# A change to a kernel

A Trainium2 kernel in raw Bass. Each change is traced through the code before it is run; then its result is given, and at the end why.

## The inputs

From the reference program:

~~~python
D_MODEL = 1024
BATCH = 1
SEQ = 256
DEPTH = 1
D_MIX = D_MODEL
D_A = D_MIX // 2
D_B = D_MIX - D_A
HEAD_CH = 64
N_HEADS_A = D_A // HEAD_CH
N_HEADS_B = D_B // HEAD_CH
CONV_A_WIDTH = 3
CONV_B_WIDTH = 31
D_IN = 3 * D_A + 2 * D_B
N_GROUPS = 4
EXPERTS_PER_GROUP = 8
N_EXPERTS = N_GROUPS * EXPERTS_PER_GROUP
TOP_K_IN_GROUP = 2
D_EXPERT = D_MODEL // 2
EPS = 1e-6
DEPTH_2 = 2
GRID_W = 64
Q_BLOCK = 128
ROPE_THETA = 10000.0
GQA_HEADS = 8
GQA_KV_HEADS = 2
GQA_GROUP = GQA_HEADS // GQA_KV_HEADS
GQA_HEAD_DIM = 64
GQA_WIDTH = GQA_HEADS * GQA_HEAD_DIM
GQA_KV_WIDTH = GQA_KV_HEADS * GQA_HEAD_DIM
MLA_HEADS = 8
MLA_Q_RANK = 256
MLA_KV_RANK = 128
MLA_NOPE_DIM = 64
MLA_ROPE_DIM = 32
MLA_V_DIM = 64
MLA_QK_DIM = MLA_NOPE_DIM + MLA_ROPE_DIM
MLA_WIDTH = MLA_HEADS * MLA_V_DIM
MIX_WIDTH = GQA_WIDTH + MLA_WIDTH
IN_SIZES = (GQA_WIDTH, GQA_KV_WIDTH, GQA_KV_WIDTH, MLA_Q_RANK, MLA_KV_RANK + MLA_ROPE_DIM)
IN_WIDTH = sum(IN_SIZES)
MEM_TOKENS = 256
MEM_HEADS = 4
def setup_inputs(seed=0):
    out = dict(first_inputs(seed))
    for name, value in second_inputs(seed + 1).items():
        if name != "x":
            out[name + "_2"] = value
    return out
def setup_inputs(seed=0):
    import zlib
    import numpy as np
    out = dict(_drawn_inputs(seed))
    spreads = {}
    factors = {'beta_a': 3.158,
     'norm_ffn_g': 2.953,
     'b_route_group': 8.0,
     'b_route_expert': 3.645,
     'gqa_q_norm_2': 6.07,
     'gqa_k_norm_2': 6.473,
     'mla_q_norm_2': 5.341,
     'mla_kv_norm_2': 3.224,
     'out_norm_gqa_2': 3.647,
     'out_norm_mla_2': 3.206,
     'ln_mem_2': 8.0,
     'ln_mem_kv_2': 8.0,
     'ln_ffn_2': 4.186,
     'ln_final_2': 2.788}
    for name, (base, spread) in spreads.items():
        noise = np.random.default_rng([zlib.crc32(name.encode()), seed]).standard_normal(out[name].shape)
        drawn = base * np.exp(spread * noise) if base else spread * noise
        out[name] = __import__('jax').numpy.asarray(drawn.astype(out[name].dtype))
    for name, factor in factors.items():
        out[name] = (out[name] * factor).astype(out[name].dtype)
    return out
~~~

## The kernel

This version passes the check below. Parts that the changes do not touch are left out, as marked.

~~~python
from contextlib import ExitStack, contextmanager
import numpy as np
import concourse.bass as bass
from concourse import mybir
F32 = mybir.dt.float32
U32 = mybir.dt.uint32
I32 = mybir.dt.int32
ALU = mybir.AluOpType
ACT = mybir.ActivationFunctionType
AX = mybir.AxisListType
P = 128
T = 256
TT = T // P
D = 1024
KD = D // P
EPS = 1e-6
BANK = 512
RING = 7
SLOT = 4096
DA = 512
CA = DA // P
TAPS_A, TAPS_B = 3, 31
PAD_A, PAD_B = TAPS_A // 2, TAPS_B // 2
GROUPS, PER_GROUP = 4, 8
E1 = GROUPS * PER_GROUP
C1 = 64
FF = 512
KF = FF // P
L2 = 2
HQ, HKV, HD = 8, 2, 64
HEADS_QK = HQ + HKV
Q_RANK, KV_RANK, NOPE, ROPE, VD = 256, 128, 64, 32, 64
QK = NOPE + ROPE
IN2 = HQ * HD + 2 * HKV * HD + Q_RANK + KV_RANK + ROPE
OFF_V = HEADS_QK * HD
OFF_QLAT = OFF_V + HKV * HD
OFF_KV = OFF_QLAT + Q_RANK
OFF_KR = OFF_KV + KV_RANK
MH, MD = 4, 128
E2 = 16
C2 = 2 * T // E2
GRID_W = 64
_COLS = {}
# ... lines 44 to 49 left out
N_CONST = _at
def shape_constants():
    c = np.zeros((P, N_CONST), np.float32)
    def put(name, value):
        a, b = _COLS[name]
        c[:, a:b] = value
# ... lines 56 to 71 left out
class Engine:
    def __init__(self, ops, sem):
        self.ops, self.sem, self.count, self.passed = ops, sem, 0, {}
    def after(self, *steps):
        for step in steps:
            if step is None:
                continue
            sem, value = step
            if self.passed.get(id(sem), 0) < value:
                self.ops.wait_ge(sem, value)
                self.passed[id(sem)] = value
    def step(self, instruction):
        instruction.then_inc(self.sem, 1)
        self.count += 1
        return (self.sem, self.count)
def build(nc, a, out):
    top = ExitStack()
    with top:
        program(nc, a, out, top)
def program(nc, a, out, top):
    def sem(name):
        return top.enter_context(nc.semaphore(name))
    def sb(name, shape, stack=top, dtype=F32):
        return stack.enter_context(nc.sbuf_tensor(name, shape, dtype))
    PE = Engine(nc.tensor, sem("pe_steps"))
    V = Engine(nc.vector, sem("vector_steps"))
    A = Engine(nc.scalar, sem("scalar_steps"))
    G = Engine(nc.gpsimd, sem("gpsimd_steps"))
    SP = Engine(nc.sync, sem("sync_steps"))
    vec, act, pool = nc.vector, nc.scalar, nc.gpsimd
    psum = top.enter_context(nc.psum_tensor("psum", [P, 8, BANK], F32))
    bank_read = [None] * 8
    bank_turn = [0]
    def next_bank():
        b = bank_turn[0] % 8
        bank_turn[0] += 1
        assert bank_read[b] != "pending", "a bank is taken whose reader isn't queued yet"
        PE.after(*(bank_read[b] or ()))
        bank_read[b] = "pending"
        return b
    def bank_free(b, *steps):
        bank_read[b] = steps
    def mm(o, lhsT, rhs, start=True, stop=True):
        return nc.tensor.matmul(o, lhsT, rhs, start=start, stop=stop)
    ring = sb("weight_ring", [P, RING, SLOT])
    ring_sems = [sem(f"slot_loaded_{i}") for i in range(RING)]
    stream = []
    def kp(w, k):
        return w.rearrange("(k p) n -> p k n", k=k)
    def pk(w, k):
        return w.rearrange("(p k) n -> p k n", k=k)
# ... lines 123 to 125 left out
    for half in range(2):
        stream.append((("w_out", half), kp(a["w_out"][0], KD)[:, :, half * 512:(half + 1) * 512]))
    def expert_stream(tag, up, gate, down, n):
        for e in range(n + 1):
            if e < n:
                stream.append(((tag, "gate", e), pk(gate[e], KD)))
                stream.append(((tag, "up", e), pk(up[e], KD)))
            if e > 0:
                stream.append(((tag, "down", e - 1), kp(down[e - 1], KF)))
    expert_stream("moe0", a["w3"][0], a["w1"][0], a["w2"][0], E1)
    for l in range(L2):
# ... lines 137 to 139 left out
        stream.append((("in", l, 2), w2in[:, :, 1024:IN2]))
        stream.append((("q_b", l), kp(a["w_q_b_2"][l], 2)))
        stream.append((("kv_b", l), kp(a["w_kv_b_2"][l], 1)))
        for half in range(2):
            stream.append((("w_o", l, half), kp(a["w_o_2"][l], KD)[:, :, half * 512:(half + 1) * 512]))
        stream.append((("mem_k", l), pk(a["w_mem_kv_2"][l], KD)[:, :, 0:512]))
        stream.append((("mem_v", l), pk(a["w_mem_kv_2"][l], KD)[:, :, 512:1024]))
        stream.append((("mem_q", l), pk(a["w_mem_q_2"][l], KD)))
        stream.append((("mem_o", l), kp(a["w_mem_o_2"][l], MH)))
        expert_stream(f"moe{l + 1}", a["w_up_2"][l], a["w_gate_2"][l], a["w_down_2"][l], E2)
    sent, taken = [0], [0]
    def send_next(released=None):
        n = sent[0]
        if n == len(stream):
            return
        sent[0] += 1
        src = stream[n][1]
        rows, cols = src.shape[1], src.shape[2]
        dst = ring[:, n % RING, 0:rows * cols].rearrange("p (k n) -> p k n", k=rows)
        SP.after(released)
        nc.sync.dma_start(dst, src).then_inc(ring_sems[n % RING], 16)
    def take(name):
        n = taken[0]
        taken[0] += 1
        assert stream[n][0] == name, (stream[n][0], name)
        rows, cols = stream[n][1].shape[1:]
        PE.after((ring_sems[n % RING], 16 * (n // RING + 1)))
        return ring[:, n % RING, 0:rows * cols].rearrange("p (k n) -> p k n", k=rows)
    def release(step):
        send_next(step)
    const = sb("shape_constants", [P, N_CONST])
    x = sb("residual", [P, TT, D])
    D_GAINS = ["norm_mix_g", "norm_ffn_g", "ln_mix_2", "ln_mem_2", "ln_mem_kv_2", "ln_ffn_2"]
    gain_rows = [(n, l) for n in D_GAINS for l in range(a[n].shape[0])]
    gains = sb("width_gains", [P, len(gain_rows), KD])
    ROWS = ["conv_b_bias", "ln_b_g", "ln_b_b", "beta_a", "beta_b", "conv_a_w",
            "out_norm_gqa_2", "out_norm_mla_2", "mla_q_norm_2", "mla_kv_norm_2"]
    row_at, n_rows = {}, 0
    for n in ROWS:
        row_at[n] = n_rows
        n_rows += int(np.prod(a[n].shape)) // P
    channel = sb("channel_vectors", [P, n_rows])
    taps_b = sb("taps_b", [P, TAPS_B * CA])
    route_w = sb("route_weights", [P, KD, GROUPS + E1])
    router2 = sb("router_weights", [P, L2, KD, E2])
    route_bias = sb("route_bias", [P, GROUPS + E1])
    qk_gain = sb("qk_gain", [P, L2, 2, HD])
    minus_half = sb("minus_half", [P, 16])
    eps_col = sb("eps_column", [P, 1])
    xr = sb("normed_rows", [P, TT, KD, P])
    hT = sb("normed_columns", [P, KD, T])
    def leave_bank(on_scalar, b, ready, copies):
        eng = A if on_scalar else V
        eng.after(ready)
        for dst, src, g in copies:
            if on_scalar:
                last = act.activation(dst, src, ACT.Copy, **({} if g is None else {"scale": g}))
            elif g is None:
                last = vec.tensor_copy(dst, src)
            else:
                last = vec.tensor_scalar(dst, src, g, None, ALU.mult)
        step = eng.step(last)
        bank_free(b, step)
        return step
    stats = sb("norm_stats", [P, 3, TT])
    junk = sb("squares", [P, TT, D])
    s_x, s_const, s_gain, s_rows, s_small = (sem(n) for n in (
        "x_loaded", "constants_loaded", "gains_loaded", "rows_loaded", "small_loaded"))
    act.dma_start(x[:, :, :], a["x"][0].rearrange("(t p) d -> p t d", p=P)).then_inc(s_x, 16)
    act.dma_start(const[:, :], a["constants"]).then_inc(s_const, 16)
    for i, (n, l) in enumerate(gain_rows):
        act.dma_start(gains[:, i, :], a[n][l].rearrange("(p k) -> p k", k=KD)).then_inc(s_gain, 16)
    gains_in = (s_gain, 16 * len(gain_rows))
    for _ in range(RING):
        send_next()
    first = ExitStack()
    rows_in = sb("rows_in", [n_rows, P], first)
    taps_in = sb("taps_in", [TAPS_B * CA, P], first)
# ... lines 218 to 223 left out
    small = 0
    def small_load(dst, src):
        nonlocal small
        pool.dma_start(dst, src).then_inc(s_small, 16)
        small += 16
    small_load(route_w[:, :, 0:GROUPS], pk(a["w_route_group"][0], KD))
# ... lines 230 to 237 left out
    def cst(name):
        lo, hi = _COLS[name]
        return const[:, lo:hi]
    ident, ones, headones, before, iota = (cst(n) for n in ("ident", "ones", "headones", "before", "iota"))
# ... lines 242 to 244 left out
    for eng in (PE, V):
# ... lines 246 to 255 left out
    for eng in (V, A):
        eng.after(channel_in, gains_in, eps_set)
    def ch(name, i, n=1):
        return channel[:, row_at[name] + i:row_at[name] + i + n]
    def power(dst, src, n, ready):
        G.after(ready)
        return G.step(pool.tensor_tensor(dst, src, minus_half[:, 0:n], ALU.pow))
    def rms_rows(src, ready, width=D):
        V.after(ready)
        s0 = V.step(vec.tensor_tensor_reduce(junk[:, 0, 0:width], src[:, 0, :], src[:, 0, :], 1.0, 0.0,
                                             ALU.mult, ALU.add, stats[:, 0, 0:1]))
        A.after(ready)
        s1 = A.step(act.activation(junk[:, 1, 0:width], src[:, 1, :], ACT.Square,
                                   accum_out=stats[:, 0, 1:2]))
        V.after(s0, s1)
        m = V.step(vec.tensor_scalar(stats[:, 1, :], stats[:, 0, :], 1.0 / width, EPS, ALU.mult, ALU.add))
        return power(stats[:, 2, :], stats[:, 1, :], TT, m)
    def norm_columns(src, ready, gain, rows, columns, rows_free=()):
        r = rms_rows(src, ready)
        V.after(r, *rows_free)
        A.after(r, *rows_free)
        by_tile = [src[:, t, :].rearrange("p (q k) -> p k q", k=KD) for t in range(TT)]
        scaled = (V.step(vec.tensor_scalar(rows[:, 0], by_tile[0], stats[:, 2, 0:1], None, ALU.mult)),
                  A.step(act.activation(rows[:, 1], by_tile[1], ACT.Copy, scale=stats[:, 2, 1:2])))
        PE.after(*scaled)
        done = []
        for k2 in range(0, KD, 2):
            b = next_bank()
            for k in (k2, k2 + 1):
                for t in range(TT):
                    o = (k - k2) * T + t * P
                    last = nc.tensor.transpose(psum[:, b, o:o + P], rows[:, t, k, :], ident)
            done.append(leave_bank((k2 // 2) % 2, b, PE.step(last),
                                   [(columns[:, k, :], psum[:, b, (k - k2) * T:(k - k2 + 1) * T],
                                     gains[:, gain, k:k + 1]) for k in (k2, k2 + 1)]))
        return done[-2:]
    def add_product(lhs, n_k, take_half, ready):
        PE.after(*ready)
        for half in range(2):
# ... lines 295 to 310 left out
    gate = sb("gate_or_c", [P, CA, T], first)
# ... lines 312 to 321 left out
    def project_part(part):
        w = take(("w_in", part))
        got = []
        for c2 in range(0, CA, 2):
            b = next_bank()
            for c in (c2, c2 + 1):
                for k in range(KD):
                    last = mm(psum[:, b, (c - c2) * T:(c - c2 + 1) * T], w[:, k, c * P:(c + 1) * P],
                              hT[:, k, :], k == 0, k == KD - 1)
            got.append((b, PE.step(last)))
        release(got[-1][1])
        return got
    def two(t, c2):
        return t[:, c2:c2 + 2, :]
    def bank2(b):
        return psum[:, b, :].rearrange("p (c t) -> p c t", c=2)
# ... lines 338 to 351 left out
    part_b = project_part(1)
    def taps(dst, src, n, weight, bias):
        acc = [None] * CA
        for j in range(n):
# ... lines 356 to 370 left out
    for i in range(2):
# ... lines 372 to 377 left out
        bank_free(part_in[i][0], va)
    def column_sum(lhsT, src, n, ready, bank=None):
        PE.after(*ready)
        b = next_bank()
        for c in range(n):
            last = mm(psum[:, b, 0:T], lhsT, src[:, c, :], c == 0, c == n - 1)
        return b, PE.step(last)
# ... lines 385 to 398 left out
    squared = A.step(act.activation(sq[:, CA:, :], yb, ACT.Square))
    b, summed = column_sum(ones, sq[:, CA:, :], CA, [squared])
    A.after(summed)
    root = A.step(act.activation(rstd[:, :], psum[:, b, 0:T], ACT.Sqrt, scale=1.0 / DA, bias=eps_col[:, :]))
    bank_free(b, root)
    V.after(root)
    inv = V.step(vec.reciprocal(rstd[:, :], rstd[:, :]))
    V.after(inv)
    normed = V.step(vec.tensor_tensor(yb, yb, rstd[:, :].unsqueeze(1).to_broadcast([P, CA, T]), ALU.mult))
    A.after(normed)
    for c in range(CA):
        s_yb = A.step(act.activation(y[:, CA + c, :], y[:, CA + c, :], ACT.Silu,
                                     scale=ch("ln_b_g", c), bias=ch("ln_b_b", c)))
    A.after(s_yb, ya)
    squared = A.step(act.activation(sq[:, :, :], y[:, :, :], ACT.Square))
    PE.after(squared)
    for c2 in range(0, 2 * CA, 2):
        b = next_bank()
        for c in (c2, c2 + 1):
            last = mm(psum[:, b, (c - c2) * T:(c - c2 + 1) * T], headones, sq[:, c, :])
        p = PE.step(last)
        A.after(p)
        root = A.step(act.activation(two(head_r, c2), bank2(b), ACT.Sqrt, scale=1.0 / 64, bias=eps_col[:, :]))
        bank_free(b, root)
        V.after(root)
        inv = V.step(vec.reciprocal(two(head_r, c2), two(head_r, c2)))
        V.after(inv)
        for c in (c2, c2 + 1):
            beta = ch("beta_a", c) if c < CA else ch("beta_b", c - CA)
            scaled = V.step(vec.scalar_tensor_tensor(out=y[:, c, :], in0=y[:, c, :], scalar=beta,
                                                     in1=head_r[:, c, :], op0=ALU.mult, op1=ALU.mult))
    x_ready = add_product(lambda k, t: y[:, k, t * P:(t + 1) * P], 2 * CA, lambda h: take(("w_out", h)),
                          [scaled])
    first.close()
    def slot_positions(stack, tag, E, chosen, ready):
        pos = sb(f"{tag}_positions", [P, TT, E], stack)
        off = sb(f"{tag}_not_chosen", [P, TT, E], stack)
        PE.after(ready)
        b = next_bank()
        mm(psum[:, b, 0:E], before, chosen[:, 0, :], True, True)
        mm(psum[:, b, E:2 * E], ones, chosen[:, 0, :], True, False)
        p = PE.step(mm(psum[:, b, E:2 * E], before, chosen[:, 1, :], False, True))
        V.after(ready)
        o = V.step(vec.tensor_scalar(off[:, :, :], chosen[:, :, :], -4096.0, 4096.0, ALU.mult, ALU.add))
        V.after(p, o)
        done = V.step(vec.tensor_tensor(pos[:, :, :], psum[:, b, 0:2 * E].rearrange("p (t e) -> p t e", t=TT),
                                        off[:, :, :], ALU.add))
        bank_free(b, done)
        V.after(done)
        return pos
    def experts(stack, tag, E, C, gain, pos, weight, ready):
        per = P // C
        n_groups = E // per
        pick = sb(f"{tag}_pick", [P, 2, TT, P], stack)
        share = sb(f"{tag}_share", [P, 2, TT, P], stack)
        shareT = sb(f"{tag}_shareT", [P, 2, T], stack)
        slotsT = sb(f"{tag}_slots_in", [P, 2, KD, P], stack)
        hidden = sb(f"{tag}_hidden", [P, 2, KF, C], stack)
        act_in = sb(f"{tag}_gate", [P, 2, KF, C], stack)
        yT = sb(f"{tag}_outT", [P, 2, KD, P], stack)
        y = sb(f"{tag}_out", [P, 2, D], stack)
        st = {}
        def gather(g):
            i = g % 2
            V.after(ready)
            V.after(st.get(("shareT_turn", g - 2)))
            V.after(st.get(("gathered_pe", g - 2)))
            for j in range(per):
                e = g * per + j
                for t in range(TT):
                    vec.tensor_scalar(pick[:, i, t, j * C:(j + 1) * C], iota[:, 0:C], pos[:, t, e:e + 1],
                                      None, ALU.is_equal)
                    last = vec.tensor_scalar(share[:, i, t, j * C:(j + 1) * C], iota[:, 0:C],
                                             pos[:, t, e:e + 1], weight[:, t, e:e + 1], ALU.is_equal, ALU.mult)
            built = V.step(last)
            PE.after(built)
            b = next_bank()
            for t in range(TT):
                last = nc.tensor.transpose(psum[:, b, t * P:(t + 1) * P], share[:, i, t, :], ident)
            p = PE.step(last)
            st["shareT_turn", g] = p
            A.after(p, st.get(("scattered_pe", g - 2)))
            c = A.step(act.activation(shareT[:, i, :], psum[:, b, 0:T], ACT.Copy))
            st["shareT", g] = c
            bank_free(b, c)
            V.after(st.get(("up_pe", g * per - per - 1)))
            for k4 in range(0, KD, 4):
                b = next_bank()
                for k in range(k4, k4 + 4):
                    o = (k - k4) * P
                    for t in range(TT):
                        last = mm(psum[:, b, o:o + P], xr[:, t, k, :], pick[:, i, t, :], t == 0, t == TT - 1)
                p = PE.step(last)
                V.after(p)
                e = V.step(vec.tensor_tensor(
                    slotsT[:, i, k4:k4 + 4, :], psum[:, b, :].rearrange("p (k s) -> p k s", k=4),
                    gains[:, gain, k4:k4 + 4].unsqueeze(2).to_broadcast([P, 4, P]), ALU.mult))
                bank_free(b, e)
            st["gathered_pe", g] = p
            st["slots", g] = e
        def up(e):
            g, j = divmod(e, per)
            i = g % 2
            PE.after(st["slots", g])
            b = next_bank()
            for m, name in enumerate(("gate", "up")):
                w = take((tag, name, e))
                for f in range(KF):
                    o = (m * KF + f) * C
                    for k in range(KD):
                        last = mm(psum[:, b, o:o + C], w[:, k, f * P:(f + 1) * P],
                                  slotsT[:, i, k, j * C:(j + 1) * C], k == 0, k == KD - 1)
                p = PE.step(last)
                release(p)
                if m == 0:
                    gate_done = p
            st["up_pe", e] = p
            A.after(p, st.get(("hidden", e - 2)))
            view = psum[:, b, 0:2 * KF * C].rearrange("p (m f c) -> p m f c", m=2, f=KF)
            s = A.step(act.activation(act_in[:, e % 2], view[:, 0], ACT.Silu))
            V.after(p, s, st.get(("down_pe", e - 2)))
            h = V.step(vec.tensor_tensor(hidden[:, e % 2], act_in[:, e % 2], view[:, 1], ALU.mult))
            st["hidden", e] = h
            bank_free(b, s, h)
        def down(e):
            g, j = divmod(e, per)
            i = g % 2
            PE.after(st["hidden", e])
            w = take((tag, "down", e))
            b = next_bank()
            for k in range(KD):
                for f in range(KF):
                    last = mm(psum[:, b, k * C:(k + 1) * C], w[:, f, k * P:(k + 1) * P],
                              hidden[:, e % 2, f, :], f == 0, f == KF - 1)
            p = PE.step(last)
            release(p)
            st["down_pe", e] = p
            A.after(p, st.get(("turned_pe", g - 2)))
            c = A.step(act.activation(yT[:, i, :, j * C:(j + 1) * C],
                                      psum[:, b, 0:KD * C].rearrange("p (k c) -> p k c", k=KD), ACT.Copy))
            bank_free(b, c)
            st["yT", g] = c
        def scatter(g):
            i = g % 2
            PE.after(st["yT", g])
            for k4 in range(0, KD, 4):
                b = next_bank()
                for k in range(k4, k4 + 4):
                    last = nc.tensor.transpose(psum[:, b, (k - k4) * P:(k - k4 + 1) * P], yT[:, i, k, :], ident)
                p = PE.step(last)
                A.after(p, st.get(("scattered_pe", g - 2)))
                c = A.step(act.activation(y[:, i, k4 * P:(k4 + 4) * P], psum[:, b, :], ACT.Copy))
                bank_free(b, c)
            st["turned_pe", g] = p
            PE.after(c, st["shareT", g])
            for t in range(TT):
                for half in range(2):
                    b = next_bank()
                    p = PE.step(mm(psum[:, b, :], shareT[:, i, t * P:(t + 1) * P],
                                   y[:, i, half * 512:(half + 1) * 512]))
                    V.after(p, st.get("added"))
                    cols = slice(half * 512, (half + 1) * 512)
                    added = V.step(vec.tensor_tensor(x[:, t, cols], x[:, t, cols], psum[:, b, :], ALU.add))
                    bank_free(b, added)
            st["scattered_pe", g] = p
            st["added"] = added
        gather(0)
        up(0)
        for e in range(1, E + 1):
            if e < E:
                if e % per == 0 or per == 1:
                    gather(e // per)
                up(e)
            down(e - 1)
            if (e - 1) % per == per - 1:
                scatter((e - 1) // per)
        return st["added"]
    def route_one(stack, ready):
        nl = GROUPS + E1
        lg = sb("route_logits", [P, TT, nl], stack)
        gmax = sb("route_gmax", [P, TT, 4], stack)
        ge = sb("route_group_exp", [P, TT, 8], stack)
        gidx = sb("route_group_index", [P, TT, 8], stack, U32)
        top = sb("route_top", [P, TT, 2, 8], stack)
        idx = sb("route_top_index", [P, TT, 2, 8], stack, U32)
        idxf = sb("route_index_f", [P, TT, 2, 8], stack)
        gsel = sb("route_group_mask", [P, TT, 8], stack)
        les = sb("route_group_logits", [P, TT, 8], stack)
        pe = sb("route_exp", [P, TT, 2], stack)
        one_hot = sb("route_one_hot", [P, TT, 2, 8], stack)
        c8 = sb("route_weights8", [P, TT, 2, 8], stack)
        wts = sb("route_combine", [P, TT, E1], stack)
        chosen = sb("route_chosen", [P, TT, E1], stack)
        PE.after(*ready, small_loaded)
        b = next_bank()
        for t in range(TT):
            for k in range(KD):
                last = mm(psum[:, b, t * nl:(t + 1) * nl], hT[:, k, t * P:(t + 1) * P], route_w[:, k, :],
                          k == 0, k == KD - 1)
        p = PE.step(last)
        def v(ins):
            V.after(V.step(ins))
        V.after(p, small_loaded)
        v(vec.memset(ge[:, :, :], -1.0))
        for t in range(TT):
            s = V.step(vec.tensor_tensor(lg[:, t, :], psum[:, b, t * nl:(t + 1) * nl], route_bias[:, :], ALU.add))
        bank_free(b, s)
        V.after(s)
        v(vec.tensor_reduce(gmax[:, :, 0:1], lg[:, :, 0:GROUPS], AX.X, ALU.max))
        g = V.step(vec.tensor_tensor(les[:, :, 0:GROUPS], lg[:, :, 0:GROUPS],
                                     gmax[:, :, 0:1].to_broadcast([P, TT, GROUPS]), ALU.subtract))
        A.after(g)
        s = A.step(act.activation(ge[:, :, 0:GROUPS], les[:, :, 0:GROUPS], ACT.Exp))
        V.after(s)
        v(vec.tensor_reduce(gmax[:, :, 1:2], ge[:, :, 0:GROUPS], AX.X, ALU.add))
        v(vec.reciprocal(gmax[:, :, 2:3], gmax[:, :, 1:2]))
        for t in range(TT):
            v(vec.max(top[:, t, 0, :], ge[:, t, :]))
            v(vec.max_index(gidx[:, t, :], top[:, t, 0, :], ge[:, t, :]))
            v(vec.tensor_copy(idxf[:, t, 0, :], gidx[:, t, :]))
            v(vec.tensor_scalar(gsel[:, t, :], iota[:, 0:8], idxf[:, t, 0, 0:1], None, ALU.is_equal))
            v(vec.tensor_tensor(gmax[:, t, 3:4], top[:, t, 0, 0:1], gmax[:, t, 2:3], ALU.mult))
            for j in range(GROUPS):
                le = lg[:, t, GROUPS + 8 * j:GROUPS + 8 * j + 8]
                if j == 0:
                    v(vec.tensor_scalar(les[:, t, :], le, gsel[:, t, 0:1], None, ALU.mult))
                else:
                    v(vec.scalar_tensor_tensor(out=les[:, t, :], in0=le, scalar=gsel[:, t, j:j + 1],
                                               in1=les[:, t, :], op0=ALU.mult, op1=ALU.add))
            v(vec.max(top[:, t, 1, :], les[:, t, :]))
            v(vec.max_index(idx[:, t, 1, :], top[:, t, 1, :], les[:, t, :]))
            v(vec.tensor_copy(idxf[:, t, 1, :], idx[:, t, 1, :]))
            last = V.step(vec.tensor_tensor(pe[:, t, :], top[:, t, 1, 0:2],
                                            top[:, t, 1, 0:1].to_broadcast([P, 2]), ALU.subtract))
        A.after(last)
        s = A.step(act.activation(pe[:, :, :], pe[:, :, :], ACT.Exp))
        V.after(s)
        v(vec.tensor_reduce(gmax[:, :, 0:1], pe[:, :, :], AX.X, ALU.add))
        v(vec.reciprocal(gmax[:, :, 1:2], gmax[:, :, 0:1]))
        v(vec.tensor_tensor(gmax[:, :, 2:3], gmax[:, :, 1:2], gmax[:, :, 3:4], ALU.mult))
        for t in range(TT):
            v(vec.tensor_scalar(pe[:, t, :], pe[:, t, :], gmax[:, t, 2:3], None, ALU.mult))
            for j in range(2):
                v(vec.tensor_scalar(one_hot[:, t, j, :], iota[:, 0:8], idxf[:, t, 1, j:j + 1], None, ALU.is_equal))
                v(vec.tensor_scalar(c8[:, t, j, :], one_hot[:, t, j, :], pe[:, t, j:j + 1], None, ALU.mult))
            v(vec.tensor_tensor(c8[:, t, 0, :], c8[:, t, 0, :], c8[:, t, 1, :], ALU.add))
            v(vec.tensor_tensor(one_hot[:, t, 0, :], one_hot[:, t, 0, :], one_hot[:, t, 1, :], ALU.add))
            for j in range(GROUPS):
                vec.tensor_scalar(wts[:, t, 8 * j:8 * j + 8], c8[:, t, 0, :], gsel[:, t, j:j + 1], None, ALU.mult)
                done = V.step(vec.tensor_scalar(chosen[:, t, 8 * j:8 * j + 8], one_hot[:, t, 0, :],
                                                gsel[:, t, j:j + 1], None, ALU.mult))
        return wts, chosen, done
    s1 = ExitStack()
    gain = gain_rows.index(("norm_ffn_g", 0))
    h_in = norm_columns(x, x_ready, gain, xr, hT)
    wts, chosen, routed = route_one(s1, h_in)
    pos = slot_positions(s1, "moe0", E1, chosen, routed)
    x_ready = experts(s1, "moe0", E1, C1, gain, pos, wts, routed)
    s1.close()
    s_row = sem("row_gain_loaded")
    row_gain_count = [0]
    def norm_rows(stack, name, src_gain, ready):
        row_gain = sb(f"{name}_row_gain", [P, D], stack)
        G.after(ready)
        pool.dma_start(row_gain[:, :], src_gain.partition_broadcast(P)).then_inc(s_row, 16)
        row_gain_count[0] += 16
        r = rms_rows(x, ready)
        V.after(r, (s_row, row_gain_count[0]))
        for t in range(TT):
            done = V.step(vec.scalar_tensor_tensor(out=x[:, t, :], in0=x[:, t, :], scalar=stats[:, 2, t:t + 1],
                                                   in1=row_gain[:, :], op0=ALU.mult, op1=ALU.mult))
        return done
    with ExitStack() as s:
        x_ready = norm_rows(s, "final1", a["norm_final_g"], x_ready)
    def softmax_heads(stack, tag, n, kdim, q_of, k_of, scale, before_turn, finish):
        w = sb(f"{tag}_weights", [P, 2, TT, T], stack)
# ... lines 675 to 678 left out
        st = {}
        def scores(h):
            i = h % 2
            b = next_bank()
            for t in range(TT):
                last = mm(psum[:, b, t * T:(t + 1) * T], q_of(h)[:, t * P:(t + 1) * P], k_of(h))
            p = PE.step(last)
            V.after(p, st.get(("exp", h - 2)))
            bank = psum[:, b, :].rearrange("p (t k) -> p t k", t=TT)
            m = V.step(vec.tensor_reduce(neg[:, i, :], bank, AX.X, ALU.max))
            V.after(m)
            m = V.step(vec.tensor_scalar(neg[:, i, :], neg[:, i, :], -scale, None, ALU.mult))
            A.after(p, m, st.get(("turned", h - 2)))
            for t in range(TT):
                s = A.step(act.activation(w[:, i, t, :], bank[:, t, :], ACT.Exp, scale=scale,
                                          bias=neg[:, i, t:t + 1], accum_out=tot[:, h, t:t + 1]))
            st["exp", h] = s
# ... lines 696 to 699 left out
            if before_turn:
                V.after(r)
                for t in range(TT):
                    st["ready", h] = V.step(vec.tensor_scalar(w[:, i, t, :], w[:, i, t, :], rec[:, h, t:t + 1],
                                                              None, ALU.mult))
        def turn(h):
            i = h % 2
            PE.after(st["ready", h])
# ... lines 708 to 730 left out
    def turn_block(src_of, n, rows, dst_of, ready, gain_of=None):
        PE.after(*ready)
        done = []
# ... lines 734 to 744 left out
    def parallel_mixer(stack, l, ready):
# ... lines 746 to 813 left out
        for half in range(2):
# ... lines 815 to 823 left out
        kv_done = e
        def rope(dst1, dst2, x1, x2, cos, sin, n, half, tmp):
            c = cos.unsqueeze(1).to_broadcast([P, n, half])
            s = sin.unsqueeze(1).to_broadcast([P, n, half])
            vec.tensor_tensor(tmp[:, 0:n, 0:half], x2, s, ALU.mult)
            vec.tensor_tensor(tmp[:, 0:n, half:2 * half], x1, s, ALU.mult)
            vec.tensor_tensor(dst1, x1, c, ALU.mult)
            m = V.step(vec.tensor_tensor(dst2, x2, c, ALU.mult))
            V.after(m)
            vec.tensor_tensor(dst1, dst1, tmp[:, 0:n, 0:half], ALU.subtract)
            r = V.step(vec.tensor_tensor(dst2, dst2, tmp[:, 0:n, half:2 * half], ALU.add))
            V.after(r)
            return r
# ... lines 837 to 855 left out
        def qk_src(i, t):
            if i < 4:
                return pair[:, t, i, :]
            return proj[:, t, HQ * HD:OFF_V]
# ... lines 860 to 888 left out
        def gqa_q(h):
            half = 64 * (h // 4)
            return qT[half:half + 64, h % 4, :]
        def gqa_k(h):
            half = 64 * (h // 4)
            return qT[half:half + 64, 4, :]
# ... lines 895 to 925 left out
    def memory_attention(stack, l, ready):
# ... lines 927 to 934 left out
        m_in = norm_columns(mem, (s_mem, 16 * (l + 1)), gain_rows.index(("ln_mem_kv_2", l)), xr, memT)
        def heads_T(name, src, dst):
            w = take(name)
            done = []
# ... lines 939 to 966 left out
        def finish(h, wT, rec):
            b = next_bank()
            for j in range(TT):
                last = mm(psum[:, b, 0:T], v[:, j, h * MD:(h + 1) * MD], wT[:, j, :], j == 0, j == TT - 1)
            p = PE.step(last)
            A.after(p)
            c = A.step(act.activation(oT[:, h, :], psum[:, b, 0:T], ACT.Copy))
            bank_free(b, c)
            return p, c
# ... lines 976 to 992 left out
    def route_two(stack, l, ready):
        aff = sb(f"r{l}_affinity", [P, TT, E2], stack)
        st_ = sb(f"r{l}_stats", [P, 2, TT], stack)
        affT = sb(f"r{l}_affinityT", [E2, T], stack)
        top = sb(f"r{l}_top", [E2, 8], stack)
        takenT = sb(f"r{l}_takenT", [E2, T], stack)
        chosen = sb(f"r{l}_chosen", [P, TT, E2], stack)
        PE.after(*ready)
        b = next_bank()
        for t in range(TT):
            for k in range(KD):
                last = mm(psum[:, b, t * E2:(t + 1) * E2], hT[:, k, t * P:(t + 1) * P], router2[:, l, k, :],
                          k == 0, k == KD - 1)
        p = PE.step(last)
        V.after(p)
        lg = psum[:, b, 0:TT * E2].rearrange("p (t e) -> p t e", t=TT)
        m = V.step(vec.tensor_reduce(st_[:, 0, :], lg, AX.X, ALU.max))
        V.after(m)
        d = V.step(vec.tensor_tensor(aff[:, :, :], lg, st_[:, 0, :].unsqueeze(2).to_broadcast([P, TT, E2]), ALU.subtract))
        bank_free(b, d)
        A.after(d)
        e = A.step(act.activation(aff[:, :, :], aff[:, :, :], ACT.Exp))
        V.after(e)
        m = V.step(vec.tensor_reduce(st_[:, 0, :], aff[:, :, :], AX.X, ALU.add))
        V.after(m)
        m = V.step(vec.reciprocal(st_[:, 1, :], st_[:, 0, :]))
        V.after(m)
        d = V.step(vec.tensor_tensor(aff[:, :, :], aff[:, :, :], st_[:, 1, :].unsqueeze(2).to_broadcast([P, TT, E2]), ALU.mult))
        PE.after(d)
        b = next_bank()
        for t in range(TT):
            last = nc.tensor.transpose(psum[0:E2, b, t * P:(t + 1) * P], aff[:, t, :], ident)
        p = PE.step(last)
        V.after(p)
        c = V.step(vec.tensor_copy(affT[:, :], psum[0:E2, b, 0:T]))
        bank_free(b, c)
        V.after(c)
        for _ in range(C2 // 8):
            m = V.step(vec.max(top[:, :], affT[:, :]))
            V.after(m)
            m = V.step(vec.match_replace(affT[:, :], top[:, :], affT[:, :], -1.0))
            V.after(m)
        m = V.step(vec.tensor_scalar(takenT[:, :], affT[:, :], 0.0, None, ALU.is_lt))
        PE.after(m)
        b = next_bank()
        for t in range(TT):
            last = nc.tensor.transpose(psum[:, b, t * E2:(t + 1) * E2], takenT[:, t * P:(t + 1) * P],
                                       ident[0:E2, 0:E2])
        p = PE.step(last)
        V.after(p)
        c = V.step(vec.tensor_copy(chosen[:, :, :], psum[:, b, 0:TT * E2].rearrange("p (t e) -> p t e", t=TT)))
        bank_free(b, c)
        return aff, chosen, c
    for l in range(L2):
        with ExitStack() as s:
            x_ready = parallel_mixer(s, l, x_ready)
        with ExitStack() as s:
            x_ready = memory_attention(s, l, x_ready)
        with ExitStack() as s:
            gain = gain_rows.index(("ln_ffn_2", l))
            h_in = norm_columns(x, x_ready, gain, xr, hT)
            aff, chosen, routed = route_two(s, l, h_in)
            pos = slot_positions(s, f"moe{l + 1}", E2, chosen, routed)
            x_ready = experts(s, f"moe{l + 1}", E2, C2, gain, pos, aff, routed)
    with ExitStack() as s:
        x_ready = norm_rows(s, "final2", a["ln_final_2"], x_ready)
    s_out = sem("output_written")
    SP.after(x_ready)
    nc.sync.dma_start(out[0].rearrange("(t p) d -> p t d", p=P), x[:, :, :]).then_inc(s_out, 16)
    nc.sync.wait_ge(s_out, 16)
    assert taken[0] == sent[0] == len(stream)
MLA_COLS = HQ * QK
_INS = ["x", "norm_mix_g", "w_in", "conv_a_w", "conv_b_w", "conv_b_bias", "ln_b_g", "ln_b_b", "beta_a",
        "beta_b", "w_out", "norm_ffn_g", "w_route_group", "b_route_group", "w_route_expert",
        "b_route_expert", "w1", "w3", "w2", "norm_final_g", "mem_2", "ln_mix_2", "w_in_2",
        "gqa_q_norm_2", "gqa_k_norm_2", "mla_q_norm_2", "mla_kv_norm_2", "w_q_b_2", "w_kv_b_2",
        "out_norm_gqa_2", "out_norm_mla_2", "w_o_2", "ln_mem_2", "ln_mem_kv_2", "w_mem_q_2",
        "w_mem_kv_2", "w_mem_o_2", "ln_ffn_2", "w_router_2", "w_gate_2", "w_up_2", "w_down_2",
        "ln_final_2"]
def kernel(**inputs):
    import concourse.bacc as bacc
    from concourse.bass_utils import run_bass_kernel_spmd
    nc = bacc.Bacc("TRN2", target_bir_lowering=False, num_devices=1)
    arrays = {n: np.ascontiguousarray(inputs[n]) for n in _INS}
    arrays["constants"] = shape_constants()
    args = {n: nc.dram_tensor(n, v.shape, mybir.dt.from_np(v.dtype), kind="ExternalInput").ap()
            for n, v in arrays.items()}
    out = nc.dram_tensor("out", (1, T, D), F32, kind="ExternalOutput").ap()
    build(nc, args, out)
    r = run_bass_kernel_spmd(nc, [arrays], core_ids=[0])
    return r.results[0]["out"]
~~~

## The check

Each version is built for the chip and then run in the instruction-level simulator with its race detector on. The run must end, and the outputs must be finite and agree with the reference within bounds. A version can fail by a data race, a semaphore race, a deadlock, NaN or inf, wrong values, a read of memory that it has not written, or a refusal by the build. The simulator fills memory that was never written with NaN and refuses most reads of bytes that still belong to an earlier tile.

## Change 1, to the kernel above

~~~diff
--- before.py
+++ after.py
@@ -186,6 +186,7 @@
     qk_gain = sb("qk_gain", [P, L2, 2, HD])
     minus_half = sb("minus_half", [P, 16])
     eps_col = sb("eps_column", [P, 1])
+    most_int = sb("largest_expert_count", [P, 1], dtype=I32)
     xr = sb("normed_rows", [P, TT, KD, P])
     hT = sb("normed_columns", [P, KD, T])
     def leave_bank(on_scalar, b, ready, copies):
@@ -445,7 +446,18 @@
                                         off[:, :, :], ALU.add))
         bank_free(b, done)
         V.after(done)
-        return pos
+        if E == E2:
+            return pos, None
+        most = sb(f"{tag}_most", [P, 2], stack)
+        PE.after(done)
+        b = next_bank()
+        mm(psum[:, b, 0:E], ones, chosen[:, 0, :], True, False)
+        p = PE.step(mm(psum[:, b, 0:E], ones, chosen[:, 1, :], False, True))
+        V.after(p)
+        m = V.step(vec.tensor_reduce(most[:, 0:1], psum[:, b, 0:E], AX.X, ALU.max))
+        bank_free(b, m)
+        V.after(m)
+        return pos, (most_int, V.step(vec.tensor_copy(most_int[:, :], most[:, 0:1])))
     def experts(stack, tag, E, C, gain, pos, weight, ready):
         per = P // C
         n_groups = E // per
@@ -455,7 +467,6 @@
         slotsT = sb(f"{tag}_slots_in", [P, 2, KD, P], stack)
         hidden = sb(f"{tag}_hidden", [P, 2, KF, C], stack)
         act_in = sb(f"{tag}_gate", [P, 2, KF, C], stack)
-        yT = sb(f"{tag}_outT", [P, 2, KD, P], stack)
         y = sb(f"{tag}_out", [P, 2, D], stack)
         st = {}
         def gather(g):
@@ -500,57 +511,47 @@
             g, j = divmod(e, per)
             i = g % 2
             PE.after(st["slots", g])
-            b = next_bank()
-            for m, name in enumerate(("gate", "up")):
+            views, ends = [], []
+            for name in ("gate", "up"):
                 w = take((tag, name, e))
+                b = next_bank()
                 for f in range(KF):
-                    o = (m * KF + f) * C
                     for k in range(KD):
-                        last = mm(psum[:, b, o:o + C], w[:, k, f * P:(f + 1) * P],
-                                  slotsT[:, i, k, j * C:(j + 1) * C], k == 0, k == KD - 1)
+                        last = mm(psum[:, b, f * P:(f + 1) * P], w[:, k, f * P:(f + 1) * P],
+                                  slotsT[:, i, k, :], k == 0, k == KD - 1)
                 p = PE.step(last)
                 release(p)
-                if m == 0:
-                    gate_done = p
+                views.append(psum[:, b, :].rearrange("p (f s) -> p f s", f=KF)[:, :, j * C:(j + 1) * C])
+                ends.append((b, p))
             st["up_pe", e] = p
-            A.after(p, st.get(("hidden", e - 2)))
-            view = psum[:, b, 0:2 * KF * C].rearrange("p (m f c) -> p m f c", m=2, f=KF)
-            s = A.step(act.activation(act_in[:, e % 2], view[:, 0], ACT.Silu))
+            A.after(ends[0][1], st.get(("hidden", e - 2)))
+            s = A.step(act.activation(act_in[:, e % 2], views[0], ACT.Silu))
+            bank_free(ends[0][0], s)
             V.after(p, s, st.get(("down_pe", e - 2)))
-            h = V.step(vec.tensor_tensor(hidden[:, e % 2], act_in[:, e % 2], view[:, 1], ALU.mult))
+            h = V.step(vec.tensor_tensor(hidden[:, e % 2], act_in[:, e % 2], views[1], ALU.mult))
             st["hidden", e] = h
-            bank_free(b, s, h)
+            bank_free(ends[1][0], h)
         def down(e):
             g, j = divmod(e, per)
             i = g % 2
             PE.after(st["hidden", e])
             w = take((tag, "down", e))
-            b = next_bank()
-            for k in range(KD):
+            slots = slice(j * C, (j + 1) * C)
+            for half in range(2):
+                b = next_bank()
                 for f in range(KF):
-                    last = mm(psum[:, b, k * C:(k + 1) * C], w[:, f, k * P:(k + 1) * P],
-                              hidden[:, e % 2, f, :], f == 0, f == KF - 1)
-            p = PE.step(last)
+                    last = mm(psum[slots, b, :], hidden[:, e % 2, f, :], w[:, f, half * 512:(half + 1) * 512],
+                              f == 0, f == KF - 1)
+                p = PE.step(last)
+                A.after(p, st.get(("scattered_pe", g - 2)))
+                c = A.step(act.activation(y[slots, i, half * 512:(half + 1) * 512], psum[slots, b, :], ACT.Copy))
+                bank_free(b, c)
             release(p)
             st["down_pe", e] = p
-            A.after(p, st.get(("turned_pe", g - 2)))
-            c = A.step(act.activation(yT[:, i, :, j * C:(j + 1) * C],
-                                      psum[:, b, 0:KD * C].rearrange("p (k c) -> p k c", k=KD), ACT.Copy))
-            bank_free(b, c)
-            st["yT", g] = c
+            st["y", g] = c
         def scatter(g):
             i = g % 2
-            PE.after(st["yT", g])
-            for k4 in range(0, KD, 4):
-                b = next_bank()
-                for k in range(k4, k4 + 4):
-                    last = nc.tensor.transpose(psum[:, b, (k - k4) * P:(k - k4 + 1) * P], yT[:, i, k, :], ident)
-                p = PE.step(last)
-                A.after(p, st.get(("scattered_pe", g - 2)))
-                c = A.step(act.activation(y[:, i, k4 * P:(k4 + 4) * P], psum[:, b, :], ACT.Copy))
-                bank_free(b, c)
-            st["turned_pe", g] = p
-            PE.after(c, st["shareT", g])
+            PE.after(st["y", g], st["shareT", g])
             for t in range(TT):
                 for half in range(2):
                     b = next_bank()
@@ -573,6 +574,105 @@
             if (e - 1) % per == per - 1:
                 scatter((e - 1) // per)
         return st["added"]
+    def overflow(tag, E, C, gain, pos, weight, most, ready, gate_w, up_w, down_w):
+        most_int, counted = most
+        for eng in (PE, V, A, G, SP):
+            eng.after(counted)
+        largest = nc.values_load(most_int[0:1, 0:1], min_val=0, max_val=T)
+        own = [top.enter_context(nc.semaphore(f"overflow_{n}")) for n in ("pe", "vector", "scalar", "load")]
+        loaded = own[3]
+        def end_of_turn():
+            nc.all_engine_barrier()
+            for x_ in own:
+                nc.sync.sem_clear(x_)
+            nc.all_engine_barrier()
+        with nc.If(largest > C):
+            with ExitStack() as s:
+                now = sb(f"{tag}_over_position", [P, 2, TT, 1], s)
+                here = sb(f"{tag}_over_positions", [P, TT, E], s)
+                pick = sb(f"{tag}_over_pick", [P, TT, C], s)
+                share = sb(f"{tag}_over_share", [P, TT, C], s)
+                shareT = sb(f"{tag}_over_shareT", [C, T], s)
+                slotsT = sb(f"{tag}_over_slots_in", [P, KD, C], s)
+                hidden = sb(f"{tag}_over_hidden", [P, 2, KF, C], s)
+                y = sb(f"{tag}_over_out", [C, D], s)
+                w = sb(f"{tag}_over_w", [P, SLOT], s)
+                for ops in (nc.tensor, nc.vector, nc.scalar, nc.gpsimd, nc.sync):
+                    for sem_, value in ready:
+                        ops.wait_ge(sem_, value)
+                copied = own[1]
+                vec.tensor_copy(here[:, :, :], pos[:, :, :]).then_inc(copied, 1)
+                end_of_turn()
+                with nc.Fori(1, T // C):
+                    vec.tensor_scalar(here[:, :, :], here[:, :, :], -float(C), None, ALU.add).then_inc(own[1], 1)
+                    end_of_turn()
+                    with nc.Fori(0, E) as e:
+                        pe, v, a_ = (Engine(o, x_) for o, x_ in zip((nc.tensor, nc.vector, nc.scalar), own))
+                        sp = nc.sync
+                        def load(src, k, after, turn):
+                            if after is not None:
+                                sp.wait_ge(*after)
+                            sp.dma_start(w[:, :].rearrange("p (k n) -> p k n", k=k),
+                                         src[bass.ds(e, 1)].squeeze(0)).then_inc(loaded, 16)
+                            pe.after((loaded, 16 * turn))
+                            return w[:, :].rearrange("p (k n) -> p k n", k=k)
+                        gate = load(gate_w.rearrange("e (p k) n -> e p k n", k=KD), KD, None, 1)
+                        vec.tensor_copy(now[:, 0], here[:, :, bass.ds(e, 1)])
+                        v.after(v.step(vec.tensor_copy(now[:, 1], weight[:, :, bass.ds(e, 1)])))
+                        for t in range(TT):
+                            vec.tensor_scalar(pick[:, t, :], iota[:, 0:C], now[:, 0, t], None, ALU.is_equal)
+                            built = v.step(vec.tensor_scalar(share[:, t, :], iota[:, 0:C], now[:, 0, t],
+                                                             now[:, 1, t], ALU.is_equal, ALU.mult))
+                        pe.after(built)
+                        for t in range(TT):
+                            nc.tensor.transpose(psum[0:C, 0, t * P:(t + 1) * P], share[:, t, :], ident)
+                        for k in range(KD):
+                            for t in range(TT):
+                                p = mm(psum[:, 1, k * C:(k + 1) * C], xr[:, t, k, :], pick[:, t, :],
+                                       t == 0, t == TT - 1)
+                        p = pe.step(p)
+                        v.after(p)
+                        vec.tensor_copy(shareT[:, :], psum[0:C, 0, 0:T])
+                        slots = v.step(vec.tensor_tensor(
+                            slotsT[:, :, :], psum[:, 1, 0:KD * C].rearrange("p (k s) -> p k s", k=KD),
+                            gains[:, gain, :].unsqueeze(2).to_broadcast([P, KD, C]), ALU.mult))
+                        pe.after(slots)
+                        for m in range(2):
+                            if m == 1:
+                                gate = load(up_w.rearrange("e (p k) n -> e p k n", k=KD), KD, p, 2)
+                            for f in range(KF):
+                                for k in range(KD):
+                                    p = mm(psum[:, 2 + m, f * C:(f + 1) * C], gate[:, k, f * P:(f + 1) * P],
+                                           slotsT[:, k, :], k == 0, k == KD - 1)
+                            p = pe.step(p)
+                        down = load(down_w.rearrange("e (k p) n -> e p k n", k=KF), KF, p, 3)
+                        a_.after(p)
+                        sil = a_.step(act.activation(hidden[:, 0], psum[:, 2, 0:KF * C].rearrange(
+                            "p (f c) -> p f c", f=KF), ACT.Silu))
+                        v.after(p, sil)
+                        h = v.step(vec.tensor_tensor(hidden[:, 1], hidden[:, 0], psum[:, 3, 0:KF * C].rearrange(
+                            "p (f c) -> p f c", f=KF), ALU.mult))
+                        pe.after(h)
+                        for half in range(2):
+                            for f in range(KF):
+                                p = mm(psum[0:C, 4 + half, :], hidden[:, 1, f, :],
+                                       down[:, f, half * 512:(half + 1) * 512], f == 0, f == KF - 1)
+                        p = pe.step(p)
+                        v.after(p)
+                        for half in range(2):
+                            c = v.step(vec.tensor_copy(y[:, half * 512:(half + 1) * 512], psum[0:C, 4 + half, :]))
+                        pe.after(c)
+                        for t in range(TT):
+                            for half in range(2):
+                                p = pe.step(mm(psum[:, 6 + half, :], shareT[:, t * P:(t + 1) * P],
+                                               y[:, half * 512:(half + 1) * 512]))
+                                cols = slice(half * 512, (half + 1) * 512)
+                                v.after(p)
+                                added = v.step(vec.tensor_tensor(x[:, t, cols], x[:, t, cols],
+                                                                 psum[:, 6 + half, :], ALU.add))
+                            pe.after(added)
+                        end_of_turn()
+        nc.end_ifs()
     def route_one(stack, ready):
         nl = GROUPS + E1
         lg = sb("route_logits", [P, TT, nl], stack)
@@ -652,8 +752,10 @@
     gain = gain_rows.index(("norm_ffn_g", 0))
     h_in = norm_columns(x, x_ready, gain, xr, hT)
     wts, chosen, routed = route_one(s1, h_in)
-    pos = slot_positions(s1, "moe0", E1, chosen, routed)
-    x_ready = experts(s1, "moe0", E1, C1, gain, pos, wts, routed)
+    pos, most = slot_positions(s1, "moe0", E1, chosen, routed)
+    with ExitStack() as s:
+        x_ready = experts(s, "moe0", E1, C1, gain, pos, wts, routed)
+    overflow("moe0", E1, C1, gain, pos, wts, most, [x_ready], a["w1"][0], a["w3"][0], a["w2"][0])
     s1.close()
     s_row = sem("row_gain_loaded")
     row_gain_count = [0]
@@ -1052,7 +1154,7 @@
             gain = gain_rows.index(("ln_ffn_2", l))
             h_in = norm_columns(x, x_ready, gain, xr, hT)
             aff, chosen, routed = route_two(s, l, h_in)
-            pos = slot_positions(s, f"moe{l + 1}", E2, chosen, routed)
+            pos, _ = slot_positions(s, f"moe{l + 1}", E2, chosen, routed)
             x_ready = experts(s, f"moe{l + 1}", E2, C2, gain, pos, aff, routed)
     with ExitStack() as s:
         x_ready = norm_rows(s, "final2", a["ln_final_2"], x_ready)
~~~

### Trace

1. The hunks in order.
   - `most_int`: a [P,1] int32 SBUF column in the top stack.
   - `slot_positions`: `(pos, None)` for 16 experts. For 32 it adds `most`, one bank, two matmuls, a max and a cast.
   - `experts`: `yT` goes.
   - `up`: two banks per expert, and each product spans all 128 slots.
   - `down`: writes rows `slots` of two banks and copies them into rows of `y`.
   - `scatter`: loses its transposes and waits for `st["y", g]`.
   - `overflow`: new conditional code with four semaphores, banks 0 to 7 and nine buffers.
   - Callers: unpack the tuple, put `experts` in an inner stack and call `overflow` once.

2. `slot_positions` with E = 32. `PE.after(done)` precedes `next_bank`, which also waits for the bank's readers. `ones` by chosen tile 0 starts columns 0:32 and `ones` by tile 1 accumulates, so every row holds the per-expert counts. V waits for `p`, reduces to `most[:, 0:1]`, waits for `m` and casts to int32. Counts up to 256 are exact. With E = 16 the return comes before any of this. The caller unpacks two values in both places.

3. `up`, full width: does every read slot have a writer? `gather` writes `pick[:, i, t, j*C:(j+1)*C]` for all `per` experts. For C = 64 that is 2×64 and for C = 32 it is 4×32, 128 either way. `slotsT[:, i, k4:k4+4, :]` then gets all 128 columns, and `PE.after(st["slots", g])` covers the second evacuation. Outputs at f*128 for f = 0..3 fill 512 floats, exactly one bank. The view at `j*C:(j+1)*C` picks this expert's slots.

4. Overwriting of `slotsT`. Gather g=2 with per=2 waits for `up_pe` of 2*2-2-1 = 1, the last expert of group 0, which used the same i = 0. Group 1 uses i = 1. For per=4, gather 2 waits for up_pe 3, again group 0's last. The wider read stays inside one i, so that wait is enough.

5. Banks in `up`. Gate takes b, pending; up takes b+1, pending. Then `bank_free(ends[0][0], s)` and `bank_free(ends[1][0], h)` name the sole reader of each. ScalarE reads the gate bank after `ends[0][1]` while PE writes another bank. V waits for `p` and `s`. `act_in[e%2]` waits for hidden e-2, and `hidden[e%2]` for down_pe e-2. V's multiply has one PSUM and one SBUF input, which is legal.

6. `down`: is the row-sliced output legal? lhsT is `hidden[:, e%2, f, :]`, [128, C]; rhs is 512 wide; the output is rows 0:64 or 64:128, or starts at 0/32/64/96 with 32 rows. The Trainium skill's TensorE page takes the column tile from the output's start partition at those four values. The start flag clears only the quadrants written, and each half is one accumulation group in its own bank, so no other open group loses bits. ScalarE reads rows `slots` and writes the same rows of `y`, so no partition is moved.

7. Do the shapes give the old result? out[c, n] = sum over f-chunk rows of hidden[row, c]·w[row, n] is the untransposed product, rows being slots j*C+c. This is what `yT` transposed used to give. `shareT` has the same slot order.

8. Waits lost with the transposes. The old code held `yT` through `turned_pe` and `y` through `scattered_pe` g-2. Now ScalarE writes `y[slots, i]` after `scattered_pe` of g-2, so scatter's reads are finished. For g=0 and 1 there is no earlier use. `PE.after(st["y", g], ...)` names the last copy of the last expert; ScalarE is strict FIFO, and its count covers the earlier copies. `release(p)` and `st["down_pe", e]` use the second half's `p`, after both halves read `w` and `hidden`. Nothing is left open.

9. Space at overflow, bytes per partition: 16 + 256 + 512 + 512 + 1024 + 2048 + 2048 + 4096 + 16384 = 26896. The old experts block took 2048·3 + 8192 + 2048·2 + 8192·2 = 34816, and the new one takes 26624. Both inner stacks are below the old peak; `most` and `most_int` add a few dozen padded bytes.

10. The branch test. `for eng in (PE, V, A, G, SP)` waits for `counted`, so `most_int` is written before any engine loads it. The body does no `Engine` step on the main counters, so an untaken branch leaves all counts and the cached `passed` values true. Bank bookkeeping is likewise unchanged. Waits for `ready` inside the branch are issued raw, so no skipped wait is cached.

11. Could memory freed from `experts` race with the branch or with `row_gain`? Final `added` waits on the last scatter matmul, which waited on the ScalarE copies; V itself is behind. Every branch engine waits for it, and G.after(x_ready) holds the later gain DMA. In-flight ring loads touch only `weight_ring`.

12. The body, if taken. `here` = pos - 64 per turn for turns 1..3, compared with iota 0..63; unchosen tokens stay above 3800. `gate_w` = w1 and `up_w` = w3, matching the stream's order (up w3, gate w1). `loaded` reaches 16, 32, 48, each waited for by PE. Loads 2 and 3 wait for the PE step that last read `w`. Each view is 4096 elements.

13. Semaphores in the body. `added` is waited for by PE inside each t, `sil` by V, `c` by PE. Banks 6 and 7 are rewritten for t=1 only after both adds. `own[1]` from the copy and from the subtraction has no explicit wait before `sem_clear`; only the barrier stands between. Whether the barrier drains VectorE is not printed, and the Trainium skill says that a drain waits for the engine to go idle. This matters only when a count exceeds 64. The earlier version drops such tokens and passes, which suggests few or none. This stays a residual risk.

14. V inside a turn: `now[:, 0]` has no increment, but the next copy's increment is waited for by V in FIFO order before the scalars are read. `now[:, 0, t]` is [P,1]. The copy to `shareT` is followed by the incremented `slots`, which PE waits for.

15. Weighing. The main path closes everywhere. The riskiest new access there is ScalarE's write to `y[slots, i, ...]`, closed by `A.after(p, st.get(("scattered_pe", g - 2)))`. What remains is the control-flow builder calls and the clear after the barrier in the branch. The forecast is a pass, with a semaphore race or a refusal as the lesser chances.

Verdict before the run: it passes the check (chance of passing: 75 in 100).

### Result

The version passed the check.

## Why change 1 passed

A near version failed with a data race:

~~~text
RaceCondition: Single-core race (core 0)
WRITE(final1_row_gain) without proper synchronization with prior op READ(moe0_most_int) which is SP_sequencer instruction #115, but this WRITE is only synchronized with SP_sequencer instructions through #107. The current op is SDMA packets on SWDGE queue 0 (qPoolDynamic) engines 0,1,2,3,4,5,6,7,8,9,10,11,12,13,14,15 (#21 on engine 0).
Prior Instruction I-4674 :  SP TensorLoad wait:S[vector_steps]>=236 out=[R[SP_tmp_load_moe0_most_int_4669]] in=[dt.int32@moe0_most_int_set:[[1, 1], [1, 1]]] 
[cut]
~~~

From that version to this one:

~~~diff
--- before.py
+++ after.py
@@ -187,4 +187,5 @@
     minus_half = sb("minus_half", [P, 16])
     eps_col = sb("eps_column", [P, 1])
+    most_int = sb("largest_expert_count", [P, 1], dtype=I32)
     xr = sb("normed_rows", [P, TT, KD, P])
     hT = sb("normed_columns", [P, KD, T])
@@ -449,5 +450,4 @@
             return pos, None
         most = sb(f"{tag}_most", [P, 2], stack)
-        most_int = sb(f"{tag}_most_int", [P, 1], stack, I32)
         PE.after(done)
         b = next_bank()
~~~

The easiest place to break is the life of `most_int`, not its first read. `overflow` has each engine load it by `values_load` after `eng.after(counted)`, and on the path around the branch `overflow` takes no step after that load. The `x_ready` that it leaves to the next caller is a vector step from before the load, so a wait for `x_ready` does not cover it.

In the near version `most_int` was `sb(f"{tag}_most_int", [P, 1], stack, I32)`, on the stack closed by `s1.close()`. `norm_rows` then allocates `final1_row_gain`, whose DMA waits only for `G.after(ready)`, a vector step. The message names exactly this pair: SP's `TensorLoad` of `moe0_most_int`, #115, against a write synchronized with SP only through #107. The loads on PE, ScalarE and VectorE also follow those engines' last steps before the DMA, so they were likely just as open. The message names only SP.

Here `most_int = sb("largest_expert_count", [P, 1], dtype=I32)` sits on `top`, so its bytes are never handed on and the late load has no later writer. `most` stays on the closed stack, but its only reader is V's cast, which precedes the `added` step that the DMA waits for.

The deciding rule comes from the code and the message: bytes freed by a stack may be rewritten only after a wait or an explicit drain that covers the last reader on every other engine.

On a chip. No chip run of this version is shown, and a pass in the simulator leaves that open.

The trace in hindsight. The forecast was right, but not for the deciding reason. Step 1 records `most_int` in the top stack, yet no step uses it. Step 10 shows only that it "is written before any engine loads it". Step 11 asks only about "memory freed from `experts`", not about what `s1.close()` frees.

Step 15 is false in "The riskiest new access there is ScalarE's write": the near run shows it is SP's load of `most_int`, closed by the allocation on `top`. The sums 26896, 34816 and 26624 recount correctly. Step 9's "few dozen padded bytes" is a guess; unpadded they are 8 and 4.

The result settles that the builder accepts the control flow. Step 13's barrier doubt stays open.

To carry over. When a change makes several engines load a register from an SBUF buffer with no completion step, check which stack owns that buffer and whether the next writer of its freed bytes waits for every loading engine.
